# A change to a kernel

A Trainium2 kernel in Tile. Each change is traced through the code before it is run; then its result is given, and at the end why.

## The reference

~~~python
import numpy as np
def setup_inputs():
    return {
        "x": np.random.randn(8192, 8192).astype(np.float32),
    }
def reference(x: np.ndarray) -> np.ndarray:
    return np.var(x, axis=1)
import numpy as _np_drawn
_drawn = setup_inputs
def setup_inputs():
    _np_drawn.random.seed(267945924)
    return _drawn()
~~~

## The kernel

This version passes the check below.

~~~python
from contextlib import ExitStack
import concourse.bass as bass
import concourse.tile as tile
from concourse import bass_utils, mybir
from concourse.masks import make_identity
from concourse._compat import with_exitstack
@with_exitstack
def kernel_body(
    ctx: ExitStack,
    tc: tile.TileContext,
    x: bass.AP,
    out: bass.AP,
):
    nc = tc.nc
    P = 128
    n, m = x.shape
    FMAX = nc.vector.BN_STATS_FMAX
    assert m % FMAX == 0
    nsub = m // FMAX
    assert n % P == 0
    ntiles = n // P
    x_t = x.rearrange("(t p) (s f) -> t p s f", p=P, f=FMAX)
    out_t = out.rearrange("(t p) -> t p", p=P)
    data = ctx.enter_context(tc.tile_pool(name="data", bufs=4))
    stats = ctx.enter_context(tc.tile_pool(name="stats", bufs=8))
    singles = ctx.enter_context(tc.tile_pool(name="singles", bufs=1))
    psum = ctx.enter_context(tc.tile_pool(name="psum", bufs=1, space=bass.MemoryType.PSUM))
    outp = ctx.enter_context(tc.tile_pool(name="outp", bufs=1))
    var_all = singles.tile([P, ntiles], mybir.dt.float32)
    ident = singles.tile([P, P], mybir.dt.float32)
    make_identity(nc, ident)
    dma_eng = [nc.sync, nc.scalar]
    CH = 2
    spc = nsub // CH
    xts = [None] * ntiles
    LOOK = 3
    def issue_dma(t):
        xt = data.tile([P, nsub, FMAX], mybir.dt.float32)
        for c in range(CH):
            lo = c * spc
            hi = lo + spc
            dma_eng[c % 2].dma_start(out=xt[:, lo:hi, :], in_=x_t[t, :, lo:hi, :])
        xts[t] = xt
    def compute(t):
        xt = xts[t]
        st = stats.tile([P, nsub, nc.vector.BN_STATS_DIM], mybir.dt.float32)
        for j in range(nsub):
            nc.vector.bn_stats(out=st[:, j, :], in_=xt[:, j, :])
        mv = stats.tile([P, nc.vector.BN_AGGR_DIM], mybir.dt.float32)
        nc.vector.bn_aggr(out=mv, in_=st)
        nc.gpsimd.tensor_copy(out=var_all[:, t : t + 1], in_=mv[:, 1:2])
    for t in range(ntiles):
        issue_dma(t)
        if t >= LOOK:
            compute(t - LOOK)
    for t in range(ntiles - LOOK, ntiles):
        compute(t)
    vp = psum.tile([ntiles, P], mybir.dt.float32)
    nc.tensor.transpose(vp, var_all, ident)
    vs = outp.tile([ntiles, P], mybir.dt.float32)
    nc.scalar.copy(vs, vp)
    nc.sync.dma_start(out=out_t, in_=vs)
_INS = ['x']
_OUTS = [((8192,), 'float32')]
def kernel(**inputs):
    import numpy as _np
    import concourse.bacc as _bacc
    import concourse.tile as _tile
    from concourse import mybir as _mybir
    from concourse.bass_utils import run_bass_kernel_spmd as _run
    nc = _bacc.Bacc("TRN2", target_bir_lowering=False, num_devices=1)
    arrays, args = {}, []
    for name in _INS:
        a = _np.ascontiguousarray(inputs[name])
        if a.dtype.kind in "iu":
            a = a.astype(_np.int64)
        arrays[f"in_{name}_dram"] = a
        args.append(nc.dram_tensor(f"in_{name}_dram", a.shape, _mybir.dt.from_np(a.dtype), kind="ExternalInput").ap())
    for i, (shape, dtype) in enumerate(_OUTS):
        dt = _mybir.dt.from_np(_np.dtype(dtype))
        args.append(nc.dram_tensor(f"out_{i}_dram", shape, dt, kind="ExternalOutput").ap())
    with _tile.TileContext(nc) as tc:
        kernel_body(tc, *args)
    r = _run(nc, [arrays], core_ids=[0])
    got = tuple(r.results[0][f"out_{i}_dram"] for i in range(len(_OUTS)))
    return got[0]
~~~

## The check

Each version is built for the chip and then run in the instruction-level simulator with its race detector on. The run must end, and the outputs must be finite and agree with the reference within bounds. A version can fail by a data race, a semaphore race, a deadlock, NaN or inf, wrong values, a read of memory that it has not written, or a refusal by the build. The simulator fills memory that was never written with NaN and refuses most reads of bytes that still belong to an earlier tile. Tile gives a tile its slot at its first write; tiles of one tag take their slots in the order in which the code first writes them, while other ready work may be reordered; a deadlock over slots is found when the kernel is built. The race detector takes semaphore waits and drains, with what follows from them, as order. Queue order serves between TensorE's matmuls and transposes, except in the row-tile case below; on another engine it does not order a compute instruction's write after an earlier compute instruction's read, whatever the distance. It also counts as data races, when nothing orders them, two engines on one PSUM bank and 32-partition quadrant, reads included; two matmuls from different row tiles of one tiling mode into one bank and quadrant; and two Pool instructions in which different Q7 cores both read or both write the same 16 partitions, the cores being counted from each operand's start partition. A wait on an engine's compute instruction covers its earlier compute instructions. Most reads of SBUF or PSUM bytes last written under another tensor's name are refused, padding included.

## Change 1, to the kernel above

~~~diff
--- before.py
+++ after.py
@@ -1,9 +1,19 @@
 from contextlib import ExitStack
 import concourse.bass as bass
 import concourse.tile as tile
-from concourse import bass_utils, mybir
+from concourse import mybir
 from concourse.masks import make_identity
 from concourse._compat import with_exitstack
+FP32 = mybir.dt.float32
+ACTF = mybir.ActivationFunctionType
+ALU = mybir.AluOpType
+class Counted:
+    def __init__(self, engine, sem):
+        self.engine, self.sem, self.n = engine, sem, 0
+    def mark(self, ins):
+        ins.then_inc(self.sem, 1)
+        self.n += 1
+        return (self.sem, self.n)
 @with_exitstack
 def kernel_body(
     ctx: ExitStack,
@@ -14,52 +24,170 @@
     nc = tc.nc
     P = 128
     n, m = x.shape
-    FMAX = nc.vector.BN_STATS_FMAX
-    assert m % FMAX == 0
-    nsub = m // FMAX
-    assert n % P == 0
-    ntiles = n // P
-    x_t = x.rearrange("(t p) (s f) -> t p s f", p=P, f=FMAX)
-    out_t = out.rearrange("(t p) -> t p", p=P)
-    data = ctx.enter_context(tc.tile_pool(name="data", bufs=4))
-    stats = ctx.enter_context(tc.tile_pool(name="stats", bufs=8))
-    singles = ctx.enter_context(tc.tile_pool(name="singles", bufs=1))
-    psum = ctx.enter_context(tc.tile_pool(name="psum", bufs=1, space=bass.MemoryType.PSUM))
-    outp = ctx.enter_context(tc.tile_pool(name="outp", bufs=1))
-    var_all = singles.tile([P, ntiles], mybir.dt.float32)
-    ident = singles.tile([P, P], mybir.dt.float32)
-    make_identity(nc, ident)
-    dma_eng = [nc.sync, nc.scalar]
-    CH = 2
-    spc = nsub // CH
-    xts = [None] * ntiles
-    LOOK = 3
-    def issue_dma(t):
-        xt = data.tile([P, nsub, FMAX], mybir.dt.float32)
-        for c in range(CH):
-            lo = c * spc
-            hi = lo + spc
-            dma_eng[c % 2].dma_start(out=xt[:, lo:hi, :], in_=x_t[t, :, lo:hi, :])
-        xts[t] = xt
-    def compute(t):
-        xt = xts[t]
-        st = stats.tile([P, nsub, nc.vector.BN_STATS_DIM], mybir.dt.float32)
-        for j in range(nsub):
-            nc.vector.bn_stats(out=st[:, j, :], in_=xt[:, j, :])
-        mv = stats.tile([P, nc.vector.BN_AGGR_DIM], mybir.dt.float32)
-        nc.vector.bn_aggr(out=mv, in_=st)
-        nc.gpsimd.tensor_copy(out=var_all[:, t : t + 1], in_=mv[:, 1:2])
-    for t in range(ntiles):
-        issue_dma(t)
-        if t >= LOOK:
-            compute(t - LOOK)
-    for t in range(ntiles - LOOK, ntiles):
-        compute(t)
-    vp = psum.tile([ntiles, P], mybir.dt.float32)
-    nc.tensor.transpose(vp, var_all, ident)
-    vs = outp.tile([ntiles, P], mybir.dt.float32)
-    nc.scalar.copy(vs, vp)
-    nc.sync.dma_start(out=out_t, in_=vs)
+    F = nc.vector.BN_STATS_FMAX
+    J = 2
+    NT = n // (P * J)
+    H = m // 2
+    SLOTS = 3
+    NA = 5120
+    x_t = x.rearrange("(t p j) f -> t p (j f)", p=P, j=J)
+    out_tj = out.rearrange("(t q) -> t q", q=P * J)
+    x_r = x.rearrange("(r p) f -> r p f", p=P)
+    out_r = out.rearrange("(r p) -> r p", p=P)
+    def sbuf(name, shape):
+        return nc.alloc_sbuf_tensor(name, shape, FP32).ap()
+    slots = [sbuf(f"slot{i}", [P, J * m]) for i in range(SLOTS)]
+    ssq = sbuf("ssq", [P, J, NT])
+    means = sbuf("means", [P, n // P])
+    mv = [sbuf(f"mv{j}", [P, 32]) for j in range(J)]
+    vl = [sbuf(f"vl{j}", [P, P]) for j in range(J)]
+    parts = sbuf("parts", [P, 2])
+    tmp = sbuf("tmp", [P, 9])
+    ident = sbuf("ident", [P, P])
+    vs = sbuf("vs", [NT - 1, P, J])
+    tail = [2048, 2048, 1024] + [F] * 5 + [F // 2] * 2
+    nb = len(tail) - 3
+    st = [sbuf("st0", [P, m // F * 6]), sbuf("st1", [P, nb * 6 + 3])]
+    pair = nc.alloc_psum_tensor("pair", [P, H], FP32).ap()
+    vps = [pair[0 : NT - 1, H - (j + 1) * F : H - (j + 1) * F + P] for j in range(J)]
+    sem = tc.alloc_semaphore
+    V, A, G, T = (Counted(e, sem(f"done_{s}")) for e, s in
+                  ((nc.vector, "v"), (nc.scalar, "a"), (nc.gpsimd, "g"), (nc.tensor, "t")))
+    landed = [sem(f"landed{i}") for i in range(SLOTS)]
+    stored = sem("stored")
+    sp = nc.sync
+    def wait(engine, *marks):
+        for s, v in marks:
+            engine.wait_ge(s, v)
+    def row_sum(acc, src, scale, *marks):
+        wait(nc.vector, *marks)
+        w = src.shape[1]
+        return V.mark(nc.vector.tensor_tensor_reduce(
+            out=pair[:, 0 : w // 2], in0=src[:, 0 : w // 2], in1=src[:, w // 2 : w],
+            scale=scale, scalar=0.0, op0=ALU.add, op1=ALU.add, accum_out=acc))
+    def row_sq(mean, src, acc, *marks):
+        wait(nc.scalar, *marks)
+        return A.mark(nc.scalar.activation(out=src, in_=src, func=ACTF.Square, bias=mean, scale=-1.0, accum_out=acc))
+    def piece(dst, src, *marks):
+        wait(sp, *marks)
+        s = sem(f"piece{len(pieces)}")
+        sp.dma_start(out=dst, in_=src).then_inc(s, 16)
+        pieces.append((s, 16))
+        return pieces[-1]
+    pieces = []
+    def rows_of(t):
+        return [slots[t % SLOTS][:, j * m : (j + 1) * m] for j in range(J)]
+    with tc.tile_critical(no_gpsimd_drain=True):
+        make_identity(nc, ident)
+        nc.gpsimd.memset(st[1][:, nb * 6 : nb * 6 + 1], float(NA))
+        for j in range(J):
+            nc.gpsimd.memset(mv[j], 0.0)
+        ready = G.mark(nc.gpsimd.memset(tmp, 0.0))
+        free = {}
+        for t in range(NT - 1):
+            last = t == NT - 2
+            rows = rows_of(t)
+            if last:
+                whole = slots[t % SLOTS]
+                got = [piece(whole[:, lo:hi], x_t[t, :, lo:hi], free[t - SLOTS])
+                       for lo, hi in ((0, m), (m, m + H), (m + H, 2 * m))]
+            else:
+                if t >= SLOTS:
+                    wait(sp, free[t - SLOTS])
+                sp.dma_start(out=slots[t % SLOTS], in_=x_t[t]).then_inc(landed[t % SLOTS], 16)
+                got = [(landed[t % SLOTS], 16 * (t // SLOTS + 1))]
+            for j in range(J):
+                c = t * J + j
+                mean = means[:, c : c + 1]
+                if last and j == J - 1:
+                    row_sum(parts[:, 0:1], rows[j][:, 0:H], 1.0 / m, got[1])
+                    ok = row_sum(parts[:, 1:2], rows[j][:, H:m], 1.0 / m, got[2])
+                    wait(nc.scalar, ok)
+                    ok = A.mark(nc.scalar.activation(out=mean, in_=parts[:, 0:1], func=ACTF.Identity,
+                                                     bias=parts[:, 1:2]))
+                else:
+                    ok = row_sum(mean, rows[j], 1.0 / m, *([got[0]] if j == 0 else []))
+                free[t] = row_sq(mean, rows[j], ssq[:, j, t : t + 1], ok)
+        all_sq = free[NT - 2]
+        r = J * (NT - 1)
+        rows = rows_of(NT - 1)
+        got = []
+        for j, widths in enumerate(([2048] * 4, tail)):
+            lo = 0
+            for w in widths:
+                got.append(((lo, w), piece(rows[j][:, lo : lo + w], x_r[r + j, :, lo : lo + w],
+                                           *([free[NT - 1 - SLOTS]] if not got else []))))
+                lo += w
+        first, second = got[:4], got[4:]
+        def bn(j, i, lo, w, *marks):
+            wait(nc.vector, *marks)
+            return V.mark(nc.vector.bn_stats(out=st[j][:, i * 6 : i * 6 + 6], in_=rows[j][:, lo : lo + w]))
+        def line(j, ok):
+            wait(nc.vector, ok, ready)
+            ok = V.mark(nc.vector.bn_aggr(out=mv[j][:, 0:2], in_=st[j]))
+            wait(nc.vector, ok)
+            for b in range(0, P, 32):
+                ok = V.mark(nc.vector.transpose(vl[j][0:32, b : b + 32], mv[j][b : b + 32, :]))
+            return ok
+        def store(dst, src, *marks):
+            wait(sp, *marks)
+            sp.dma_start(out=dst, in_=src).then_inc(stored, 16)
+        i = 0
+        for (lo, w), ok in first:
+            for c in range(lo, lo + w, F):
+                ok = bn(0, i, c, F, ok) if c == lo else bn(0, i, c, F)
+                i += 1
+        line0 = line(0, ok)
+        k, s2, s3, m_a, d, e, q1, q2, q3 = [tmp[:, i : i + 1] for i in range(9)]
+        parts1 = [(rows[1][:, lo : lo + w], ok) for (lo, w), ok in second[:3]]
+        ok_k = row_sum(k, parts1[0][0], 1.0 / 2048, parts1[0][1])
+        row_sq(k, parts1[0][0], q1, ok_k)
+        ok2 = row_sum(s2, parts1[1][0], 1.0 / NA, parts1[1][1])
+        row_sq(k, parts1[1][0], q2, ok2)
+        for j in range(J):
+            wait(nc.tensor, *([ready, all_sq] if j == 0 else []))
+            t_ok = T.mark(nc.tensor.transpose(vps[j], ssq[:, j, 0 : NT - 1], ident))
+            wait(nc.vector, t_ok)
+            vs_ok = V.mark(nc.vector.tensor_scalar(out=vs[:, :, j], in0=vps[j], scalar1=1.0 / m, scalar2=None,
+                                                   op0=ALU.mult))
+        ok3 = row_sum(s3, parts1[2][0], 1.0 / NA, parts1[2][1])
+        sq3 = row_sq(k, parts1[2][0], q3, ok3)
+        g = nc.gpsimd
+        b = nb * 6
+        def small(ins, *marks):
+            return G.mark(ins)
+        wait(g, ok2)
+        ok = small(g.tensor_scalar(out=m_a, in0=k, scalar1=2048.0 / NA, scalar2=0.0, op0=ALU.mult, op1=ALU.add))
+        wait(g, ok)
+        ok = small(g.tensor_tensor(out=m_a, in0=m_a, in1=s2, op=ALU.add))
+        wait(g, ok, ok3)
+        ok = small(g.tensor_tensor(out=st[1][:, b + 1 : b + 2], in0=m_a, in1=s3, op=ALU.add))
+        wait(g, ok)
+        ok = small(g.tensor_tensor(out=d, in0=st[1][:, b + 1 : b + 2], in1=k, op=ALU.subtract))
+        wait(g, ok)
+        ok = small(g.tensor_tensor(out=e, in0=d, in1=d, op=ALU.mult))
+        wait(g, ok)
+        ok = small(g.tensor_scalar(out=e, in0=e, scalar1=float(NA), scalar2=0.0, op0=ALU.mult, op1=ALU.add))
+        wait(g, ok, sq3)
+        ok = small(g.tensor_tensor(out=q1, in0=q1, in1=e, op=ALU.subtract))
+        wait(g, ok)
+        ok = small(g.tensor_tensor(out=q2, in0=q2, in1=q1, op=ALU.add))
+        wait(g, ok)
+        g_ok = small(g.tensor_tensor(out=st[1][:, b + 2 : b + 3], in0=q3, in1=q2, op=ALU.add))
+        for i, ((lo, w), ok) in enumerate(second[3:]):
+            ok = bn(1, i, lo, w, ok)
+        wait(nc.vector, g_ok)
+        line1 = line(1, ok)
+        store(out_r[r : r + 1], vl[0][1:2, :], line0)
+        store(out_tj[0:16], vs[0:16], vs_ok)
+        store(out_tj[16 : NT - 1], vs[16 : NT - 1])
+        store(out_r[r + 1 : r + 2], vl[1][1:2, :], line1)
+    tc.close()
+    tc.compile()
+    nc.gpsimd.wait_ge(stored, 64)
+    end = nc.cur_bb.bb.instructions
+    held = next(i for i in reversed(list(end)) if i.engine == g.engine)
+    print([i.name for i in end], held.name)
 _INS = ['x']
 _OUTS = [((8192,), 'float32')]
 def kernel(**inputs):
~~~

### Trace

1. Diff in order.
- The header adds `FP32`, `ACTF`, `ALU` and class `Counted`, which adds 1 to a semaphore per marked instruction and returns (sem, n).
- The pools are replaced by fixed buffers: three slots [128,16384], ssq [128,2,32], means, mv, vl, parts, tmp, ident, vs [31,128,2], st0 [128,96], st1 [128,45], and PSUM `pair` [128,4096].
- Semaphores: done_v/a/g/t, landed0..2, stored, and one per piece.
- The main loop covers t=0..30 with a Vector row sum and a Scalar centred square. Group 31 comes in 14 pieces, using bn_stats and a mixed combination.
- Output becomes four stores on SP.
- The end adds `tc.close()`, `tc.compile()`, a Pool wait on stored ≥ 64, a search and a print.

2. Space. Slots take 3·65536 = 196608 B. The rest is 256+256+256+1024+8+36+512+1024+384+180 = 3936 B. The total of 200544 B is below about 208 KiB by about 12 KiB. `pair` takes 16 KiB, exactly the eight banks.

3. Slot reuse. Trips t=0,1,2 load without a wait. At t=3 SP waits free[0], the Scalar mark of row j=1, which itself waited for Vector's sum. Both readers of slot 0 are done. At t=15 landed0 is awaited at 16·6=96, and DMA 15 was issued only after free[12]. That follows Vector's wait for 80, so only one DMA per landed semaphore is in flight. At t=30 slot 0 gets three pieces behind free[27], each with its own semaphore. At t=31 slot 1 waits free[28], and the later pieces sit behind that wait on SP.

4. Can Scalar's in-place square meet Vector's read? `row_sq(mean, rows[j], ..., ok)` waits the Vector mark of that same row. The bias column is written by that instruction too. For t=30, j=1, Vector waits got[1] and got[2], Scalar waits the second sum before reading parts, and the square waits the Identity's own mark. Ordered.

5. PSUM. Row sums of 8192 columns write `pair` 0:4096, always from Vector in fp32, and nobody reads that data. Transpose j=0 writes columns 3584:3712 (bank 7); j=1 writes 3072:3200 (bank 6). TensorE waits all_sq, which follows the t=30 sums, hence every full-width Vector write. The sums that may run beside it have w=2048 or 1024 and write 0:1024 or 0:512, banks 0 and 1. Vector reads bank 7 after t_ok while TensorE may write bank 6. No bank is shared.

6. Transpose shapes: input [128,31], identity [128,128], output [31,128]. ident precedes `ready` on Pool, and ready is waited by TensorE. The inner instructions of make_identity are not printed.

7. Group 31, row 62. Four pieces of 2048 give 16 bn_stats and 96 columns, equal to st0. bn_aggr waits the last mark and ready. mv is zeroed by Pool, so the 32×32 transposes read written bytes. vl row 1 holds the variance.

8. Row 63. The tail is 5120 + 2560 + 512 = 8192, and nb = 7. bn writes columns 0..41; column 42 holds 5120, 43 the mean and 44 the second moment. Mean = k·2048/5120+s2+s3. Second moment = q1+q2+q3 − 5120·(mean−k)², which is the correct identity for sums centred on k. Fifteen triples feed bn_aggr; the Trainium skill does not say whether an odd count is refused.

9. Pool chain. Each operation waits its predecessor, ok2 precedes k and s2, ok3 precedes s3, and sq3 precedes the q columns. Vector had waited ready before writing tmp, and Scalar's q1 follows ok_k. The final aggregation waits g_ok. Operands are SBUF only, so the bar on PSUM operands for Pool is not met with here.

10. Output layout. Row = 256t+2p+j matches vs[t,p,j] flattened against out_tj. The store pairs [16,256] with [16,128,2]: equal counts and unequal ranks. The builder's shape rule is not printed. The first vs store waits vs_ok; the second follows it on SP. Output ranges are disjoint.

11. `stored` takes 4·16 = 64, and the only wait is for the full 64, so sharing it is harmless there. Where is that wait? It is outside the critical section and after `tc.close()` and `tc.compile()`. Scheduling and the kernel tail happen on leaving the context, so the wait is appended behind whatever tail those calls emit. Nothing inside the critical section waits for the stores, and `no_gpsimd_drain=True` removes a drain as well.

12. Consequence. If the tail clears the semaphores obtained by `tc.alloc_semaphore`, the clear is not ordered with the four stores' increments. A DMA completes when its bytes land, not when SP's queue moves on. A Pool wait for 64 placed after such a clear cannot order it, and could even never be met. The tail's content is not printed.

13. The last two lines look for a final Pool instruction named `held` and only print it; nothing is moved. A search made after `wait_ge` may also find the wait itself. The name suggests that a tail instruction was to be placed after the wait, and this version leaves it before. The surrounding `with` also exits a second time after the explicit close; how that behaves is not printed.

14. Weighing. The data path, banks and arithmetic close at their waits. The riskiest place is the end: `nc.gpsimd.wait_ge(stored, 64)` is the only order for the stores, and it stands behind the closed context's tail. A semaphore race between the stores' increments and a tail clear is the likeliest failure. Next come a build refusal at the second close or at the rank mismatch, then a hang. A pass remains possible if the tail touches no such semaphore.

Verdict before the run: it fails with a semaphore race (chance of passing: 40 in 100).

### Result

The version failed with a data race.

~~~text
RaceCondition: Single-core race (core 0)
READ(ident) without proper synchronization with prior op WRITE(ident) which is Pool instruction #5, but this READ is only synchronized with Pool instructions through #4.
Prior Instruction I-57 :  PL Memset out=[dt.float32@ident_set:[[128, 128], [1, 128]]] mode=Const constant=0 
Current Instruction I-58 :  PL TensorScalarAffineSelect out=[dt.float32@ident_set:[[128, 128], [1, 128]]] in=[R[Pool_val_1065353216_59], dt.float32@ident_set:[[128, 128], [1, 128]]] base=0 pattern=[[-1, 128]] channel_multiplier=1 compare_op=AluOpType.not_equal fill_value=nan 
~~~

## Trying a fix

The message names two Pool instructions on `ident`: I-57, a memset of zeros that is Pool instruction #5, and I-58, an affine select that reads the zeros back and fills the diagonal. The select is synchronised only through #4. Both come from `make_identity(nc, ident)`. In the old kernel `ident` was a pool tile and Tile supplied the wait; change 1 put the call on a raw buffer inside `tc.tile_critical`, where only written waits exist. Pool queue order does not make the read safe. The later mark `ready` orders readers on other engines, but nothing between these two instructions. A repair must put a completion wait or an explicit drain between them, so the pair is written out with the message's operands. The printed Pool chain that ends in `g_ok` already waits link by link.

~~~diff
--- before.py
+++ after.py
@@ -79,5 +79,7 @@
         return [slots[t % SLOTS][:, j * m : (j + 1) * m] for j in range(J)]
     with tc.tile_critical(no_gpsimd_drain=True):
-        make_identity(nc, ident)
+        wait(nc.gpsimd, G.mark(nc.gpsimd.memset(ident, 0.0)))
+        nc.gpsimd.affine_select(out=ident, in_=ident, pattern=[[-1, P]], compare_op=ALU.not_equal,
+                                fill=1.0, base=0, channel_multiplier=1)
         nc.gpsimd.memset(st[1][:, nb * 6 : nb * 6 + 1], float(NA))
         for j in range(J):
~~~

Pool now waits for the memset's own mark before the select reads `ident`. That mark is number 1 of `done_g`, so `ready` becomes 2; `Counted` shifts every later count with it, and `ready` still covers the select for TensorE. No space is added. The select's argument names are not printed and could be refused. The first fault may have hidden the tail question of steps 11 and 12: the wait on `stored` stands after `tc.close()`. Chance of passing: 54 in 100.

The patched version failed with a data race.

~~~text
RaceCondition: Single-core race (core 0)
WRITE(pair) without proper synchronization with prior op WRITE(pair) which is DVE instruction #1, but this WRITE is only synchronized with DVE instructions through #0.
Prior Instruction I-68 : DVE TENSOR_TENSOR_REDUCE_ADD_ADD wait:S[landed0]>=16 out=[dt.float32@pair_set:[[4096, 128], [1, 4096]], dt.float32@means_set:[[64, 128], [1, 1]]] in=[dt.float32@slot0_set:[[16384, 128], [1, 4096]], dt.float32@slot0_set+4096:[[16384, 128], [1, 4096]], 0, 0.0001220703125] isa_opcode=174 verify=True op_name=TENSOR_TENSOR_REDUCE_ADD_ADD rd1_en=True subdim=0 shape=CustomDveShape.TTSS imm2=0.0 row=1 perf_max=0 stateful=False 
[cut]
~~~

### A second try, on top of the first

The first fault is gone and one that it hid now shows; its diagnosis stood. The message says that a write of `pair` must follow DVE instruction #1, I-68, but is synchronised only through #0. I-68 is the first row sum: `landed0` at 16, both halves of the j=0 row in `slot0`, scratch output 4096 columns. The current instruction is cut; likely it is the j=1 sum, which gets no marks and writes the same columns. Step 5 saw only Vector there and missed that its queue does not order the writes. Every `row_sum` reuses columns from 0, so the wait on Vector's latest mark belongs inside that function. The end carries step 11's defect too: Pool's wait for `stored` comes after the closed context. It moves behind the last store, and the search and print go with it.

~~~diff
--- before.py
+++ after.py
@@ -62,4 +62,6 @@
     def row_sum(acc, src, scale, *marks):
         wait(nc.vector, *marks)
+        if V.n:
+            wait(nc.vector, (V.sem, V.n))
         w = src.shape[1]
         return V.mark(nc.vector.tensor_tensor_reduce(
@@ -185,10 +187,7 @@
         store(out_tj[16 : NT - 1], vs[16 : NT - 1])
         store(out_r[r + 1 : r + 2], vl[1][1:2, :], line1)
+        wait(g, (stored, 64))
     tc.close()
     tc.compile()
-    nc.gpsimd.wait_ge(stored, 64)
-    end = nc.cur_bb.bb.instructions
-    held = next(i for i in reversed(list(end)) if i.engine == g.engine)
-    print([i.name for i in end], held.name)
 _INS = ['x']
 _OUTS = [((8192,), 'float32')]
~~~

Each row sum now follows the completion of every earlier marked Vector instruction, so writes to `pair` cannot overlap. Vector waits only for its own past marks, which adds no cycle. Pool's last wait counts all four stores, 4 times 16, and none of them needs later Pool work, so it can be met before the context closes. What remains open is the unprinted tail and the interleaved columns of `vs`, written by two Vector instructions on disjoint elements. Chance of passing: 68 in 100.

The patched version passed the check.

The runs confirm both waits: the memset's mark before the select, and Vector's latest mark before each sum after the first. The later write of the second pair is cut from its message, so that it is the j=1 sum is inferred. It was not run on a chip. "carries step 11's defect too" is unproven: the moved `stored` wait was never tested alone and rests on an unprinted tail. The select's argument names were a guess, which the build accepted. The sums for `k` and `s3` also wait for unrelated Vector work.

## Why change 1 failed

The deciding rule comes from the first message: queue order on Pool does not order this read after the write. Inside `tc.tile_critical` only the kernel's own waits apply. In the passing kernel the same `make_identity` call stood outside any critical section, and Tile generated the semaphore.

The second message, with the patch that passed, gives the rule for Vector: two writes of the same bytes of `pair` need a wait as well, even when both come from Vector and nobody reads the data. As nothing reads what a row sum leaves in `pair`, the order of two such writes cannot change an output; that wait answers the check's rule. The passing kernel had no such scratch output; each `bn_stats` wrote its own columns of `st`.

Chip harm from the first race is unclear. The Trainium skill's GPSIMD page reports stale reads where a different core wrote the partitions. Here both operands cover the 128 partitions of `ident` from the same start, so each core reads what it wrote itself.

The trace in hindsight. Step 6 says nothing false but stopped short. It noted "The inner instructions of make_identity are not printed" and, for the order on `ident`, checked only that `ident` precedes `ready` and that TensorE waits `ready`. The body is unprinted, but one constant memset cannot make an identity, so dependent writes to `ident` were to be expected. Step 9 checked the waits of the later Pool chain and never applied the same test to the setup.

Step 5 looked for two engines on one bank and for readers of `pair`, and took "always from Vector" as enough. It did not ask what orders one full-width sum after another. Step 14's claim that the data path closes at its waits is therefore false twice.

Step 14 and the verdict ranked the closing wait first, on a clear that step 12 only supposed in an unprinted tail; the failure was a data race, not a semaphore race. No run shows that the failing version's ending is faulty: the patched version moves that wait and passes, but together with the wait in `row_sum`. It keeps the explicit close and the stores' unequal ranks, so neither refusal feared in step 14 came. The sums in steps 2, 3, 7 and 8 recount correctly.

To carry over. When a helper call that issues several dependent instructions is moved into a critical section, check for a semaphore wait or a drain between its own dependent instructions; a mark after the call orders only what waits on it. Check repeated writes to the same bytes of one scratch buffer in the same way, even with no reader and on one engine, unless that engine is TensorE, where queue order serves except across row tiles.
